# A change to a kernel

A Trainium2 kernel in Tile for eight cores. Each change is traced through the code before it is run; then its result is given, and at the end why.

## The inputs

From the reference program:

~~~python
D_MODEL = 2048
BATCH = 1
SEQ = 256
DEPTH = 2
N_MIXERS = 2
N_CONF = (DEPTH + 1) // 2
N_MAMBA = DEPTH // 2
CONF_KERNEL = 31
D_FF = 4 * D_MODEL
MB_EXPAND = 2
D_INNER = MB_EXPAND * D_MODEL
MB_HEADDIM = 64
MB_HEADS = D_INNER // MB_HEADDIM
MB_GROUPS = 8
MB_HPG = MB_HEADS // MB_GROUPS
MB_STATE = 128
MB_CONV = 4
MB_CHUNK = 128
MB_CONV_CH = D_INNER + 2 * MB_GROUPS * MB_STATE
MB_IN_COLS = 2 * D_INNER + 2 * MB_GROUPS * MB_STATE + MB_HEADS
EPS = 1e-6
kernel_name = "hybrid_conformer_conv_mamba2_ssd_adaln"
_drawn_inputs = setup_float32
def setup_float32(seed: int = 0) -> dict:
    key = jax.random.key(0)
    ks = jax.random.split(key, 32)
    f32 = jnp.float32
    def nrm(k, shape, scale):
        return jax.random.normal(k, shape, f32) * scale
    dt0 = jnp.exp(jax.random.uniform(ks[20], (N_MAMBA, MB_HEADS), f32, np.log(1e-3), np.log(1e-1)))
    dt_bias = dt0 + jnp.log(-jnp.expm1(-dt0))
    a_log = jnp.log(jax.random.uniform(ks[21], (N_MAMBA, MB_HEADS), f32, 1.0, 16.0))
    return {
        "x": nrm(ks[0], (BATCH, SEQ, D_MODEL), 1.0),
        "c": nrm(ks[1], (BATCH, D_MODEL), 1.0),
        "w_mod": nrm(ks[2], (DEPTH, D_MODEL, 6 * D_MODEL), 0.5 * D_MODEL ** -0.5),
        "b_mod": nrm(ks[3], (DEPTH, 6 * D_MODEL), 0.02),
        "norm_mix_g": 1.0 + nrm(ks[4], (DEPTH, D_MODEL), 0.02),
        "norm_mlp_g": 1.0 + nrm(ks[5], (DEPTH, D_MODEL), 0.02),
        "final_norm_g": 1.0 + nrm(ks[6], (D_MODEL,), 0.02),
        "cf_w_pw1": nrm(ks[7], (N_CONF, D_MODEL, 2 * D_MODEL), D_MODEL ** -0.5),
        "cf_b_pw1": nrm(ks[8], (N_CONF, 2 * D_MODEL), 0.02),
        "cf_w_dw": nrm(ks[9], (N_CONF, CONF_KERNEL, D_MODEL), CONF_KERNEL ** -0.5),
        "cf_b_dw": nrm(ks[10], (N_CONF, D_MODEL), 0.02),
        "cf_ln_g": 1.0 + nrm(ks[11], (N_CONF, D_MODEL), 0.02),
        "cf_ln_b": nrm(ks[12], (N_CONF, D_MODEL), 0.02),
        "cf_w_pw2": nrm(ks[13], (N_CONF, D_MODEL, D_MODEL), D_MODEL ** -0.5),
        "cf_b_pw2": nrm(ks[14], (N_CONF, D_MODEL), 0.02),
        "mb_w_in": nrm(ks[15], (N_MAMBA, D_MODEL, MB_IN_COLS), D_MODEL ** -0.5),
        "mb_conv_w": nrm(ks[16], (N_MAMBA, MB_CONV, MB_CONV_CH), MB_CONV ** -0.5),
        "mb_conv_b": nrm(ks[17], (N_MAMBA, MB_CONV_CH), 0.02),
        "mb_dt_bias": dt_bias,
        "mb_a_log": a_log,
        "mb_d": 1.0 + nrm(ks[18], (N_MAMBA, MB_HEADS), 0.02),
        "mb_norm_g": 1.0 + nrm(ks[19], (N_MAMBA, D_INNER), 0.02),
        "mb_w_out": nrm(ks[22], (N_MAMBA, D_INNER, D_MODEL), D_INNER ** -0.5),
        "mlp_w1": nrm(ks[23], (DEPTH, D_MODEL, D_FF), D_MODEL ** -0.5),
        "mlp_w2": nrm(ks[24], (DEPTH, D_FF, D_MODEL), D_FF ** -0.5),
    }
def setup_float32(seed=0):
    import zlib
    import numpy as np
    out = dict(_drawn_inputs(seed))
    spreads = {}
    factors = {'norm_mix_g': 6.126,
     'norm_mlp_g': 4.384,
     'final_norm_g': 7.93,
     'cf_b_pw1': 8.0,
     'cf_b_dw': 6.936,
     'cf_ln_g': 8.0,
     'cf_ln_b': 8.0,
     'cf_b_pw2': 8.0,
     'mb_conv_b': 54.687,
     'mb_d': 64.0,
     'mb_norm_g': 64.0}
    for name, (base, spread) in spreads.items():
        noise = np.random.default_rng([zlib.crc32(name.encode()), seed]).standard_normal(out[name].shape)
        drawn = base * np.exp(spread * noise) if base else spread * noise
        out[name] = __import__('jax').numpy.asarray(drawn.astype(out[name].dtype))
    for name, factor in factors.items():
        out[name] = (out[name] * factor).astype(out[name].dtype)
    return out
def setup_inputs():
    return {k: jnp.asarray(v).astype(jnp.bfloat16) for k, v in setup_float32(0).items()}
~~~

## The kernel

This version passes the check below. Parts that the changes do not touch are left out, as marked.

~~~python
from concourse import mybir
import concourse.bass as bass
G8 = [list(range(8))]
AX = ("core_a", "core_b", "hbm")
BF = mybir.dt.bfloat16
F32 = mybir.dt.float32
I32 = mybir.dt.int32
ET = mybir.EngineType
ACT = mybir.ActivationFunctionType
ALU = mybir.AluOpType
EPS = 1e-6
KS = list(range(0, 16, 2)) + list(range(1, 16, 2))
NRING = 12
WINDOW = 7
def input_shard_spec():
    return {
        "norm_mix_g": (None, AX),
        "norm_mlp_g": (None, AX),
        "final_norm_g": (AX,),
        "cf_w_dw": (None, None, AX),
        "cf_b_dw": (None, AX),
        "cf_ln_g": (None, AX),
# ... lines 23 to 33 left out
def kernel(tc, ins, outs):
# ... lines 35 to 46 left out
    ):
        nc.allow_non_contiguous_dma(reason="small vectors").__enter__()
        def mmps(shape, dt=F32):
            return psA.tile(shape, dt, name="mm", tag="mm")
        def smps(shape, dt=F32):
            return psB.tile(shape, dt, name="sm", tag="sm")
        def spin(n):
            ps = smps([128, 128])
            for _ in range(n):
                nc.tensor.matmul(ps[:], lhsT=identb[:], rhs=identb[:], start=True, stop=True)
        wq = []
        def wdma(dst, src):
            ins_ = nc.sync.dma_start(out=dst, in_=src)
            if len(wq) >= WINDOW:
                tc.add_manual_dep(
                    ins_.ins, wq[-WINDOW].ins.name,
                    mybir.DependencyInfo(mybir.DependencyClass.Sync, mybir.DependencyReason.DATA),
                    reason="bounded weight queue",
                )
            wq.append(ins_)
        def col_chunk(src, c0, nm):
            w = ring.tile([128, 16, 256], BF, name="w", tag="w")
            v = src.rearrange("(k p) c -> p k c", p=128)
            for q in range(8):
                wdma(w[:, 2 * q:2 * q + 2, :], v[:, 2 * q:2 * q + 2, c0])
            return w
        def row_chunk(src, kt, c0, n, nm):
            w = ring.tile([128, kt, n], BF, name="w", tag="w")
            v = src.rearrange("(k p) c -> p k c", p=128)
            n_ = min(kt, 8)
            step = kt // n_
            for q in range(n_):
                wdma(w[:, q * step:(q + 1) * step, :], v[:, q * step:(q + 1) * step, c0:c0 + n])
            return w
        identb = cp.tile([128, 128], BF, name="identb")
        identf = cp.tile([128, 128], F32, name="identf")
        triu = cp.tile([128, 128], F32, name="triu")
        trilb = cp.tile([128, 128], BF, name="trilb")
        triub = cp.tile([128, 128], BF, name="triub")
        onesf = cp.tile([128, 128], F32, name="onesf")
        onesb = cp.tile([128, 1], BF, name="onesb")
        mhalf = cp.tile([128, 1], F32, name="mhalf")
        magic = cp.tile([128, 1], I32, name="magic")
        crow = cp.tile([16, 128], BF, name="crow")
        VA = cp.tile([16, 256], BF, name="VA")
        VT = cp.tile([31, 256], BF, name="VT")
        VB = cp.tile([6, 256], BF, name="VB")
        VC = cp.tile([6, 768], BF, name="VC")
        xt = wp.tile([128, 2, 2048], BF, name="xt", tag="xt")
# ... lines 96 to 107 left out
        vb = [wp.tile([128, 286], BF, name=f"vb{a}") for a in range(2)]
        for a in range(2):
            nc.vector.memset(vb[a][:, 0:30], 0.0)
        pays = [wp.tile([128, 2, 132], BF, name=f"pay{t}") for t in range(2)]
# ... lines 112 to 122 left out
        trilf = t1p.tile([128, 128], F32, name="trilf")
        nc.gpsimd.affine_select(out=trilf[:], in_=onesf[:], compare_op=ALU.is_gt, fill=0.0, base=0,
                                pattern=[[-1, 128]], channel_multiplier=1)
        def rsqrt(y, x, hook=None):
            yi = y.bitcast(I32)
            nc.vector.tensor_scalar(yi, x.bitcast(I32), 1, None, ALU.logical_shift_right)
            nc.vector.tensor_tensor(yi, magic[:], yi, ALU.subtract)
            tq = tp.tile([128, 1], F32, name="tq")
            for c3 in (3.0, 12.0):
                nc.vector.tensor_scalar(tq[:], y, y, x, ALU.mult, ALU.mult)
                nc.vector.scalar_tensor_tensor(out=y, in0=tq[:], scalar=c3, in1=y, op0=ALU.subtract, op1=ALU.mult)
                if hook and c3 == 3.0:
                    hook()
        wm = [ins["w_mod"][i] for i in range(2)]
        def mod_chunk(i, s):
            return col_chunk(wm[i], bass.ds(pid * 256 + s * 2048, 256), f"m{i}{s}")
        w_sc = mod_chunk(0, 1)
# ... lines 140 to 145 left out
        xl = wp.tile([128, 2, 256], BF, name="xl")
# ... lines 147 to 151 left out
        csg = cp.tile([16, 128], F32, name="csg")
        chl = cp.tile([16, 2, 128], BF, name="chl")
        scT = cp.tile([128, 16, 2], BF, name="scT")
# ... lines 155 to 162 left out
        def columns(V, rows, n, name):
            pt_ = smps([128, n, rows + rows % 2], BF)
            for j in range(n):
                nc.tensor.transpose(pt_[:, j, 0:rows], V[:, 128 * j:128 * j + 128], identb[0:rows, 0:rows])
            cl = cp.tile([128, n, rows], F32, name=name)
            nc.vector.tensor_copy(cl[:], pt_[:, :, 0:rows])
            return cl
        dwc = columns(VT, 31, 2, "dwc")
        diag = wp.tile([128, 62, 128], BF, name="diag", tag="diag")
# ... lines 172 to 175 left out
        def diags(n, eng):
            for _ in range(min(n, len(dq[eng]))):
                j = dq[eng].pop(0)
                sc_ = dwc[:, j % 2, j // 2:j // 2 + 1]
                if eng:
                    nc.scalar.activation(diag[:, j, :], identb[:], ACT.Copy, scale=sc_)
                else:
                    nc.vector.tensor_scalar(diag[:, j, :], identb[:], sc_, None, ALU.mult)
        mod = [cp.tile([128, 6, 2], F32, name=f"mod{i}") for i in range(2)]
        Gs = cp.tile([128, 4, 2], F32, name="Gs")
# ... lines 186 to 205 left out
        def tick():
            if side:
                side.pop(0)()
        def drain():
            while side:
                tick()
        def mod_side(i, s, w, ev=True):
            box = []
            def one(a, k):
                if not box:
                    box.append(smps([128, 2, 2]))
                    mods[i, s] = [box[0][:, b, :] for b in range(2)]
                nc.tensor.matmul(box[0][:, a, :], lhsT=w[:, k, a * 128:a * 128 + 128], rhs=scT[:, k, :],
                                 start=(k == 0), stop=(k == 15))
                if a == 1 and k == 15 and ev:
                    mod_ev(i, s)
# ... lines 222 to 224 left out
        def mod_ev(i, s):
            pss = mods[i, s]
            for a in range(2):
                nc.vector.tensor_scalar(mod[i][:, s, a:a + 1], pss[a][:, 0:1], colsA[:, a, 6 * i + s:6 * i + s + 1], pss[a][:, 1:2],
                                        ALU.add, ALU.add)
            if s in (1, 4):
                g = colsA[:, :, 12 + i] if s == 1 else colsB[:, :, i]
                nc.vector.scalar_tensor_tensor(out=Gs[:, 2 * i + (s == 4), :], in0=mod[i][:, s, :], scalar=1.0, in1=g,
                                               op0=ALU.add, op1=ALU.mult)
        mpays = [wp.tile([128, 2], F32, name=f"mpay{j}") for j in range(2)]
        malls = [wp.tile([128, 8, 2], F32, name=f"mall{j}") for j in range(2)]
        def mod_send(j, src):
            nc.vector.tensor_copy(mpays[j][:], src)
            inc = c_.remote_dma_broadcast_einops(malls[j][:], mpays[j][:], remote_sem=c_.sems[j], repeat="R p f -> S p R f")
            c_.wait_inc(c_.sems[j], inc, acquire=[malls[j][:]])
        sall = [wp.tile([128, 8, 2], F32, name=f"sall{t}") for t in range(2)]
        def opn(stream, bufs, n=1):
            with tc.collective(replica_groups=G8, shared_outs=bufs, sems=n, stream=stream) as c__:
                c__.wait_entry_barrier(synchronizes=bufs)
            return c__
        sq_junk = wp.tile([128, 2048], BF, name="sqj", tag="la0")
        u0 = wp.tile([128, 2, 16, 130], BF, name="u0", tag="u0")
        gmix = wp.tile([128, 16], F32, name="gmix")
        def x_sq(t):
            ss = tp.tile([128, 2], F32, name="ss")
            for q in range(2):
                nc.scalar.activation(sq_junk[:, 0:1024], xt[:, t, 1024 * q:1024 * q + 1024], ACT.Square, accum_out=ss[:, q:q + 1])
            return ss
        def x_rs(ss):
            rs = tp.tile([128, 1], F32, name="rs")
            nc.vector.tensor_add(rs[:], ss[:, 0:1], ss[:, 1:2])
            nc.vector.tensor_scalar(rs[:], rs[:], 1.0 / 2048, EPS, ALU.mult, ALU.add)
            nc.gpsimd.tensor_tensor(rs[:], rs[:], mhalf[:], ALU.pow)
            return rs
        def x_xn(t, rs):
            xn = wp.tile([128, 2048], BF, name=f"xn{t}", tag=f"xn{t}")
            nc.vector.tensor_scalar(xn[:], xt[:, t, :], rs[:], None, ALU.mult)
            return xn
        def x_tr(xn):
            pxs = []
            for q in range(2):
                px = mmps([128, 8, 128], BF)
                for j in range(8):
                    nc.tensor.transpose(px[:, j, :], xn[:, (8 * q + j) * 128:(8 * q + j + 1) * 128], identb[:])
                pxs.append(px)
            return pxs
        def u0_mod():
            nc.vector.tensor_copy(gmix[:].rearrange("p (r a) -> p r a", a=2), malls[0][:])
        def u0_shift():
            sh = malls[1][:]
            hi, lo = (u0[:, 0, :, j].rearrange("p (r a) -> p r a", a=2) for j in (128, 129))
            nc.vector.tensor_copy(hi, sh)
            nc.vector.tensor_sub(lo, sh, hi)
        def u0_apply(t, q, pxs):
            nc.vector.tensor_mul(u0[:, t, 8 * q:8 * q + 8, 0:128], pxs[q][:], gmix[:, 8 * q:8 * q + 8].unsqueeze(2).broadcast_to([128, 8, 128]))
# ... lines 280 to 301 left out
        la = [wp.tile([128, 8, 2, 128], BF, name=f"la{t}", tag=f"la{t}") for t in range(2)]
        c_la = [opn(f"l{t}", [la[t][:]]) for t in range(2)]
        def shift_send():
            mod_mm(0, 0, w_sh, True)
            mod_send(1, mod[0][:, 0, :])
        pvs = [[None, None], [None, None]]
        bcol = cp.tile([128, 2, 2], F32, name="bcol")
        def pw1(t, half, hook=None):
            w = wg if half else wa
            n = 130 if t == 0 and half == 1 else 128
            pvs[t][half] = mmps([128, 2, n])
            for m in range(2):
                for k in range(16):
                    nc.tensor.matmul(pvs[t][half][:, m, :], lhsT=w[:, k, m * 128:m * 128 + 128], rhs=u0[:, t, k, 0:n],
                                     start=(k == 0), stop=(k == 15))
                if hook and m == 0:
                    hook()
        pw1(0, 0, shift_send)
        gt_ = wp.tile([128, 2, 8, 2, 132], BF, name="gath", tag="xt")
        gath = [gt_[:, t] for t in range(2)]
        c_g = [opn(f"g{t}", [gath[t]]) for t in range(2)]
        recvs = []
        for t in range(2):
            rt_ = wp.tile([128, 2, 8, 128], BF, name=f"recv{t}", tag=f"xn{t}")
            recvs.append([rt_[:, a] for a in range(2)])
        c_x = [opn("x0", recvs[0], 2), None]
        dtb = cp.tile([128, 8], BF, name="dtb")
        alog = cp.tile([128, 8], BF, name="alog")
        dsk = cp.tile([128, 4], BF, name="dsk")
        fg = cp.tile([128, 256], BF, name="fg")
# ... lines 332 to 347 left out
        maskneg = cp.tile([128, 128], BF, name="maskneg")
        nc.gpsimd.tensor_scalar(maskneg[:], trilf[:], -1e30, None, ALU.mult)
        hT = [[wp.tile([128, 2, 128], F32, name=f"hT{t}_{v}", tag=f"hT{t}_{v % 2}") for v in range(4)] for t in range(2)]
        def bias_cols():
            psh = smps([128, 2, 2])
            for m in range(2):
                for k in range(16):
                    nc.tensor.matmul(psh[:, m, :], lhsT=wa[:, k, m * 128:m * 128 + 128], rhs=u0[:, 0, k, 128:130],
                                     start=(k == 0), stop=(k == 15))
            for half in (1, 0):
                for m in range(2):
                    hi, lo = ((pvs[0][1][:, m, 128:129], pvs[0][1][:, m, 129:130]) if half else (psh[:, m, 0:1], psh[:, m, 1:2]))
                    nc.vector.tensor_scalar(bcol[:, m, half:half + 1], hi, colsA[:, m, 14 + half:15 + half], lo, ALU.add, ALU.add)
        def glu(t):
            for m in range(2):
                sg = tp.tile([128, 128], F32, name="sg")
                nc.scalar.activation(sg[:], pvs[t][1][:, m, 0:128], ACT.Sigmoid, bias=bcol[:, m, 1:2])
                nc.vector.scalar_tensor_tensor(out=vb[m][:, 30 + 128 * t:158 + 128 * t], in0=pvs[t][0][:, m, 0:128],
                                               scalar=bcol[:, m, 0:1], in1=sg[:], op0=ALU.add, op1=ALU.mult)
        def x_res(t):
            ph = smps([128, 2, 128], BF)
            for a in range(2):
                nc.tensor.transpose(ph[:, a, :], xl[:, t, a * 128:(a + 1) * 128], identb[:])
            nc.scalar.copy(hT[t][0][:], ph[:])
        def rowdiag(cols_, n, scale):
            dg = tp.tile([128, n, 128], F32, name=f"dg{n}")
            for j in range(n):
                nc.vector.tensor_scalar(dg[:, j, :], identf[:], cols_[:, j:j + 1], scale, ALU.mult, ALU.mult)
            return dg
        def rowmm(dg, n):
            pb = smps([128, n, 128])
            nc.tensor.matmul(pb[:], lhsT=onesf[:], rhs=dg[:], start=True, stop=True)
            return pb
        def rowbc(cols_, n, tag, scale=1.0, pool=None):
            pb = rowmm(rowdiag(cols_, n, scale), n)
            rb = (pool or tp).tile([128, n, 128], F32, name=f"rb{n}{tag}")
            nc.vector.tensor_copy(rb[:], pb[:])
            return rb
        spay = [wp.tile([128, 2], F32, name=f"spay{t}") for t in range(2)]
        lpay = [wp.tile([128, 2, 128], BF, name=f"lpay{t}") for t in range(2)]
        ys, ybs = [], []
        for t in range(2):
            ys.append(wp.tile([128, 2, 128], F32, name=f"y{t}", tag=f"y{t}"))
            ybs.append(wp.tile([128, 2, 2, 128], BF, name=f"yb{t}", tag=f"yb{t}"))
        def dwconv_mm(t, a, hook=None):
            pc = mmps([128, 128])
            for j in range(31):
                if hook and j == 14:
                    hook()
                nc.tensor.matmul(pc[:], lhsT=diag[:, 2 * j + a, :], rhs=vb[a][:, 128 * t + j:128 * t + j + 128],
                                 start=(j == 0), stop=(j == 30))
            return pc
        def dwconv_post(t, a, pc):
            nc.vector.tensor_scalar(ys[t][:, a, :], pc[:], colsB[:, a, 2:3], None, ALU.add)
            nc.scalar.activation(ybs[t][:, 1, a], pc[:], ACT.Square, bias=colsB[:, a, 2:3])
            nc.vector.tensor_copy(ybs[t][:, 0, a], ys[t][:, a, :])
        def dwconv(t, a):
            dwconv_post(t, a, dwconv_mm(t, a))
        def ln_stats(t):
            pst = smps([128, 2])
            for q in range(2):
                for a in range(2):
                    nc.tensor.matmul(pst[:, q:q + 1], lhsT=ybs[t][:, q, a, :], rhs=onesb[:], start=(a == 0), stop=(a == 1))
            nc.vector.tensor_scalar(spay[t][:], pst[:], 1.0 / 2048, None, ALU.mult)
            inc = c_st[t].remote_dma_broadcast_einops(sall[t][:], spay[t][:], remote_sem=c_st[t].sems[0], repeat="R p f -> S p R f")
            c_st[t].wait_inc(c_st[t].sems[0], inc, acquire=[sall[t][:]])
        def ln_p1(t, hook=None):
            st = tp.tile([128, 2], F32, name="st")
            nc.vector.tensor_reduce(st[:], sall[t][:].rearrange("p r f -> p f r"), mybir.AxisListType.X, ALU.add)
            va = tp.tile([128, 1], F32, name="va")
            nc.vector.tensor_scalar(va[:], st[:, 0:1], st[:, 0:1], st[:, 1:2], ALU.mult, ALU.subtract)
            nc.vector.tensor_scalar(va[:], va[:], -1.0, EPS, ALU.mult, ALU.add)
            rr = tp.tile([128, 2], F32, name="rr")
            if hook:
                hook()
            rsqrt(rr[:, 0:1], va[:])
            nc.vector.tensor_mul(rr[:, 1:2], st[:, 0:1], rr[:, 0:1])
            return rowdiag(rr, 2, 1.0 / 16)
        def ln_p2(t, c, dg=None, rb=None):
            rb = rb or rowmm(dg, 2)
            yn = t1p.tile([128, 2, 128], F32, name="yn")
            for a in range(2):
                nc.vector.tensor_mul(yn[:, a, :], ys[t][:, a, :], rb[:, 0, :])
                nc.vector.tensor_sub(yn[:, a, :], yn[:, a, :], rb[:, 1, :])
                nc.scalar.activation(lpay[t][:, a, :], yn[:, a, :], ACT.Silu, scale=colsB[:, a, 3:4], bias=colsB[:, a, 4:5])
                inc = c.remote_dma_broadcast_einops(la[t][:, :, a, :], lpay[t][:, a, :], remote_sem=c.sems[0], repeat="R p f -> S p R f")
            c.wait_inc(c.sems[0], 2 * inc, acquire=[la[t][:]])
        def g_bc(t, a):
            c = c_g[t]
            inc = c.remote_dma_broadcast_einops(gath[t][:, :, a, :], pays[t][:, a, :], remote_sem=c.sems[0], repeat="R p f -> S p R f")
            if a:
                c.wait_inc(c.sems[0], 2 * inc, acquire=[gath[t]])
        def send_a(t, h, i, which, a):
            if a == 0:
                nc.vector.tensor_copy(pays[t][:, :, 128:129], mod[i][:, 0 if which == 0 else 3, :].unsqueeze(2))
            nc.vector.tensor_scalar(pays[t][:, a, 0:128], h[:, a, :], Gs[:, 2 * i + which, a:a + 1], None, ALU.mult)
            nc.scalar.activation(hs[t][:, a, :], h[:, a, :], ACT.Square)
            if a == 0:
                g_bc(t, 0)
        def send_b(t, c):
            pay = pays[t]
            pst = smps([128, 1])
            for a in range(2):
                nc.tensor.matmul(pst[:], lhsT=hs[t][:, a, :], rhs=onesb[:], start=(a == 0), stop=(a == 1))
            nc.vector.tensor_copy(pay[:, 1, 130:131], pst[:])
            nc.vector.tensor_sub(pay[:, 1, 131:132], pst[:], pay[:, 1, 130:131])
            g_bc(t, 1)
        hs = [wp.tile([128, 2, 128], BF, name=f"hs{t}") for t in range(2)]
        def send_h(t, h, i, which, c):
            for a in range(2):
                send_a(t, h, i, which, a)
            send_b(t, c)
        def norm_r1(t, nm):
            st = tp.tile([128, 1], F32, name="st1")
            nc.vector.tensor_reduce(st[:], gath[t][:, :, 1, 130:132], mybir.AxisListType.XY, ALU.add)
            ms = tp.tile([128, 1], F32, name="ms")
            nc.vector.tensor_scalar(ms[:], st[:], 1.0 / 2048, EPS, ALU.mult, ALU.add)
            rc = wp.tile([128, 1], F32, name=f"rc{t}_{nm}")
            rsqrt(rc[:], ms[:])
            return rc, rowdiag(rc, 1, 1.0 / 16)
        def norm_r2(t, dg):
            pb = rowmm(dg, 1)
            rb = wp.tile([128, 1, 128], F32, name=f"rb1h{t}")
            nc.vector.tensor_copy(rb[:], pb[:])
            return rb
        pb2 = cp.tile([128, 2], F32, name="pb2")
        hb = [wp.tile([128, 2, 128], F32, name=f"hb{t}") for t in range(2)]
        def pw2(t, hook=None):
            pm = [mmps([128, 128]) for m in range(2)]
            for m in range(2):
                for k in KS:
                    nc.tensor.matmul(pm[m][:], lhsT=w_pw2[:, k, m * 128:m * 128 + 128], rhs=la[t][:, k // 2, k % 2, :],
                                     start=(k == 0), stop=(k == 15))
                nc.vector.scalar_tensor_tensor(out=hT[t][1][:, m, :], in0=pm[m][:], scalar=mod[0][:, 2, m:m + 1], in1=hb[t][:, m, :],
                                               op0=ALU.mult, op1=ALU.add)
                send_a(t, hT[t][1], 0, 1, m)
            if hook:
                hook()
# ... lines 486 to 501 left out
        warm = cp.tile([1, 8], F32, name="warm")
# ... lines 503 to 510 left out
        def mk_hb(t):
            for a in range(2):
                nc.vector.tensor_scalar(hb[t][:, a, :], hT[t][0][:, a, :], pb2[:, a:a + 1], None, ALU.add)
        mk_hb(0)
        mod_ev(0, 4)
# ... lines 516 to 526 left out
        def mk_parts(t):
            pt_ = wp.tile([128, 2, 8, 128], BF, name=f"part{t}", tag=f"la{t}")
            parts[t] = [pt_[:, a] for a in range(2)]
        def evac_norm(t, ps, n, rb):
            tm = tp.tile([128, 2, 128], F32, name="tm")
            sc = tp.tile([128, 2], F32, name="shc")
            nc.vector.tensor_copy(sc[:, 0:n], ps[:, 0:n, 128])
            nc.vector.tensor_mul(tm[:, 0:n, :], ps[:, 0:n, 0:128], rb[:].broadcast_to([128, n, 128]))
            return tm, sc
        def mm_k16(ps_ap, w, m, g):
            for k in range(16):
                nc.tensor.matmul(ps_ap, lhsT=w[:, k, m * 128:m * 128 + 128], rhs=g[:, k // 2, k % 2, 0:129],
                                 start=(k == 0), stop=(k == 15))
                tick()
        hid = [wp.tile([128, 8, 128], BF, name=f"hid{t}") for t in range(2)]
        def mlp1(t, w1, nm, ev=None):
            def evac(q):
                tm, sc = evac_norm(t, pss[q], 2, rb)
                r_ = tp.tile([128, 2, 128], F32, name="rl")
                for j in range(2):
                    nc.scalar.activation(r_[:, j, :], tm[:, j, :], ACT.Relu, bias=sc[:, j:j + 1])
                nc.scalar.activation(hid[t][:, 2 * q:2 * q + 2, :], r_[:], ACT.Square)
            pss = []
            for q in range(4):
                ps = mmps([128, 2, 129])
                for j in range(2):
                    mm_k16(ps[:, j, :], w1[q], j, gath[t])
                pss.append(ps)
                if q == 0:
                    _, dg = norm_r1(t, nm)
                if q == 1:
                    rb = norm_r2(t, dg)
                    evac(0)
                if q:
                    evac(q)
                for f in (ev or {}).get(q, ()):
                    f()
        def a2a(t, a, c):
            inc = c.remote_dma_broadcast_einops(recvs[t][a], parts[t][a], remote_sem=c.sems[a], rearrange="R p S f -> S p R f")
            c.wait_inc(c.sems[a], inc, acquire=[recvs[t][a]])
        def evac_part(t, a, q, ps):
            if q == 0:
                nc.vector.tensor_copy(parts[t][a][:, 4 * q:4 * q + 4, :], ps[:])
            else:
                nc.scalar.copy(parts[t][a][:, 4 * q:4 * q + 4, :], ps[:])
        def mlp2(t, w2, c, mid=None, hook=None):
            pss = [[None, None], [None, None]]
            def mm(a, q, j, lo, hi):
                S = 4 * q + j
                if lo == 0 and j == 0:
                    pss[a][q] = mmps([128, 4, 128])
                for k in range(lo, hi):
                    c0 = (S % 2) * 256 + a * 128
                    nc.tensor.matmul(pss[a][q][:, j, :], lhsT=w2[S // 2][:, k, c0:c0 + 128], rhs=hid[t][:, k, :],
                                     start=(k == 0), stop=(k == 7))
# ... lines 582 to 596 left out
        def reduce_(t, a):
            rd = tp.tile([128, 128], F32, name=f"rd{a}")
            nc.vector.tensor_reduce(rd[:], recvs[t][a].rearrange("p r f -> p f r"), mybir.AxisListType.X, ALU.add)
            return rd
        red = {}
        def reduce_early(t, a):
            red[t, a] = reduce_(t, a)
        def residual(t, a, hin, hout, g):
            rd = red.pop((t, a), None) or reduce_(t, a)
            nc.vector.scalar_tensor_tensor(out=hout[:, a, :], in0=rd[:], scalar=g[:, a:a + 1], in1=hin[:, a, :],
                                           op0=ALU.mult, op1=ALU.add)
# ... lines 608 to 610 left out
        def send_1():
            send_b(1, c_g[1])
            c_x[1] = opn("x1", recvs[1], 2)
# ... lines 614 to 616 left out
        mk_parts(1)
        c_g[0] = opn("g0", [gath[0]])
        colsC = columns(VC, 6, 6, "colsC")
        diagm = wp.tile([128, 24, 128], BF, name="diagm", tag="u0")
        dmq = list(range(24))
        def mk_diagm():
            for j in range(6):
                k = dmq.pop(0)
                if j % 2:
                    nc.scalar.activation(diagm[:, k, :], identb[:], ACT.Copy, scale=colsC[:, k // 4, k % 4:k % 4 + 1])
                else:
                    nc.vector.tensor_scalar(diagm[:, k, :], identb[:], colsC[:, k // 4, k % 4:k % 4 + 1], None, ALU.mult)
        mlp2(0, w2, c_x[0], hook=mk_diagm)
        g20, g11 = mod[0][:, 5, :], mod[1][:, 2, :]
        def resid(t, a, v, g, i, which):
            def f():
                residual(t, a, hT[t][v], hT[t][v + 1], g)
                send_a(t, hT[t][v + 1], i, which, a)
            return f
        def send(t, x=True):
            def f():
                send_b(t, c_g[t])
                c_x[t] = opn(f"x{t}", recvs[t], 2)
            return f
        def mods_b():
            mod_side(1, 1, w_11)
            mod_side(1, 0, w_10)
            mod_side(0, 5, w_05)
        mlp1(1, w1, "0", {1: [mods_b], 3: [drain, resid(0, 0, 1, g20, 1, 0)]})
        wi = ins["mb_w_in"][0]
        wdt = cp.tile([128, 16, 8], BF, name="wdt")
        wdma(wdt[:], wi.rearrange("(k p) c -> p k c", p=128)[:, :, bass.ds(pid * 8 + 10240, 8)])
        wBC = ring.tile([128, 16, 256], BF, name="w", tag="w")
# ... lines 650 to 654 left out
        wZ = [col_chunk(wi, bass.ds(pid * 512 + 256 * q, 256), "wz") for q in range(2)]
        w_12 = mod_chunk(1, 2)
        MB = wp.tile([128, 62, 128], BF, name="MB", tag="diag")
        mbf = MB[:].rearrange("p a b -> p (a b)")
        mo = 0
        def carve(*shape):
            nonlocal mo
            n = 1
            for d in shape:
                n *= d
            v = mbf[:, mo:mo + n]
            mo += n
            if len(shape) == 2:
                return v.rearrange("p (a b) -> p a b", a=shape[0])
            return v
# ... lines 670 to 672 left out
        Abc = cp.tile([128, 8], F32, name="Abc")
        nc.scalar.activation(Abc[:], alog[:], ACT.Exp)
        dskf = cp.tile([128, 4], F32, name="dskf")
# ... lines 676 to 680 left out
        xde = wp.tile([128, 8, 64], BF, name="xde")
        dts = [wp.tile([128, 8], F32, name=f"dt{t}") for t in range(2)]
        dA = [wp.tile([128, 2, 8], BF, name=f"dA{t}") for t in range(2)]
        def w_dt(t):
            g = gath[t]
            pd = smps([128, 2, 8])
            for k in range(16):
                nc.tensor.matmul(pd[:, 0, :], lhsT=g[:, k // 2, k % 2, 0:128], rhs=wdt[:, k, :], start=(k == 0), stop=(k == 15))
            for k in range(16):
                nc.tensor.matmul(pd[:, 1, :], lhsT=g[:, k // 2, k % 2, 128:129].broadcast_to([128, 128]), rhs=wdt[:, k, :],
                                 start=(k == 0), stop=(k == 15))
            return pd
        rbs = [None, None]
        def dt_post(t, pd, rc):
            db = tp.tile([128, 8], F32, name="db")
            nc.vector.tensor_add(db[:], pd[:, 1, :], dtb[:])
            dr = tp.tile([128, 8], F32, name="dr")
            nc.vector.tensor_scalar(dr[:], pd[:, 0, :], rc[:], 1.0 / 16, ALU.mult, ALU.mult)
            nc.vector.tensor_add(dr[:], dr[:], db[:])
            na = tp.tile([128, 8], F32, name="na")
            nc.vector.tensor_scalar(na[:], dr[:], -1.0, None, ALU.mult)
            nc.vector.tensor_tensor(na[:], na[:], dr[:], ALU.min)
            nc.scalar.activation(na[:], na[:], ACT.Exp)
            nc.scalar.activation(na[:], na[:], ACT.Ln, bias=1.0)
            return dr, na
        def dt_post_b(t, dr, na):
            nc.vector.scalar_tensor_tensor(out=dts[t][:], in0=dr[:], scalar=0.0, in1=na[:], op0=ALU.max, op1=ALU.add)
            da = tp.tile([128, 8], F32, name="da")
            nc.vector.tensor_mul(da[:], dts[t][:], Abc[:])
            nc.vector.tensor_copy(dA[t][:, 0, :], da[:])
            nc.vector.tensor_sub(dA[t][:, 1, :], da[:], dA[t][:, 0, :])
            nc.vector.tensor_scalar(ndA[t][:], dA[t][:], -1.0, None, ALU.mult)
        def w_main(t, w):
            ps = mmps([128, 2, 129])
            for j in range(2):
                mm_k16(ps[:, j, :], w, j, gath[t])
            return ps
        def xbc_post(t, m0, ps):
            tm, sc = evac_norm(t, ps, 2, rbs[t])
            for j in range(2):
                nc.scalar.activation(xbc[:, m0 + j, 3 + 128 * t:131 + 128 * t], tm[:, j, :], ACT.Identity, bias=sc[:, j:j + 1])
        def w_conv(t, m0):
            pc = mmps([128, 2, 128])
            for j in range(2):
                for tap in range(4):
                    nc.tensor.matmul(pc[:, j, :], lhsT=diagm[:, 4 * (m0 + j) + tap, :],
                                     rhs=xbc[:, m0 + j, 128 * t + tap:128 * t + tap + 128], start=(tap == 0), stop=(tap == 3))
            for j in range(2):
                nc.scalar.activation(xc[t][:, m0 + j, :], pc[:, j, :], ACT.Silu, bias=colsC[:, m0 + j, 4:5])
        def z_post(t, q, ps):
            tm, sc = evac_norm(t, ps, 2, rbs[t])
            for j in range(2):
                nc.scalar.activation(zs[t][:, 2 * q + j, :], tm[:, j, :], ACT.Silu, bias=sc[:, j:j + 1])
        ndA = [wp.tile([128, 2, 8], BF, name=f"ndA{t}") for t in range(2)]
        est = wp.tile([128, 8], F32, name="est")
        diagD = wp.tile([128, 4, 128], BF, name="diagD")
        for a in range(4):
            nc.gpsimd.tensor_scalar(diagD[:, a, :], identb[:], dskf[:, a:a + 1], None, ALU.mult)
        def ssd_x(t):
            px = smps([128, 4, 128], BF)
            for a in range(4):
                nc.tensor.transpose(px[:, a, :], xc[t][:, a, :], identb[:])
            nc.vector.tensor_mul(xdt[t], px[:].rearrange("p a (s f) -> p (a s) f", s=2),
                                 dts[t][:].unsqueeze(2).broadcast_to([128, 8, 64]))
        def ssd_end():
            pa = smps([128, 8])
            for j in range(2):
                nc.tensor.matmul(pa[:], lhsT=trilb[:], rhs=dA[0][:, j, :], start=(j == 0), stop=(j == 1))
            return pa
        def ssd_mm(t):
            pcb = smps([128, 128])
            nc.tensor.matmul(pcb[:], lhsT=xc[t][:, 4, :], rhs=xc[t][:, 5, :], start=True, stop=True)
            pbs = []
# ... lines 754 to 766 left out
        def ssd_exp(t, pp):
            pcb, pbs = pp
            cm = tp.tile([128, 128], BF, name="cb")
            nc.vector.tensor_copy(cm[:], pcb[:])
            for hh in range(2):
                ex = tp.tile([128, 4, 128], BF, name="ex")
                nc.scalar.activation(ex[:], pbs[hh][:], ACT.Exp)
                nc.vector.tensor_mul(scr[t][:, 4 * hh:4 * hh + 4, :], ex[:], cm[:].unsqueeze(1).broadcast_to([128, 4, 128]))
        yoff = wp.tile([128, 4, 128], BF, name="yoff")
        def ssd_off_mm():
            pcb = smps([128, 128])
            nc.tensor.matmul(pcb[:], lhsT=xc[0][:, 4, :], rhs=xc[1][:, 5, :], start=True, stop=True)
            cb = tp.tile([128, 128], BF, name="cb01")
# ... lines 780 to 785 left out
            er = t1p.tile([128, 4, 128], F32, name="er")
            nc.scalar.activation(er[:], prow[:], ACT.Exp)
            return cb, er
        def ssd_off(cb, er):
            po = mmps([128, 4, 128])
            for a in range(4):
                nc.tensor.matmul(po[:, a, :], lhsT=xde[:].rearrange("p h f -> p (h f)")[:, 128 * a:128 * a + 128], rhs=cb[:], start=True, stop=True)
            nc.vector.tensor_mul(yoff[:], po[:], er[:])
        yns = [wp.tile([128, 4, 128], BF, name=f"ynm{t}") for t in range(2)]
        ysqs = [t1p.tile([128, 4, 128], BF, name="ysq") for t in range(2)]
        def ssd_y(t):
            py = mmps([128, 4, 128])
            if t:
                nc.tensor.matmul(py[:], lhsT=identb[:], rhs=yoff[:], start=True, stop=False)
            for a in range(4):
                nc.tensor.matmul(py[:, a, :], lhsT=diagD[:, a, :], rhs=xc[t][:, a, :], start=(t == 0), stop=False)
                for h in (2 * a, 2 * a + 1):
                    nc.tensor.matmul(py[64 * (h % 2):64 * (h % 2) + 64, a, :], lhsT=xdt[t][:, h, :], rhs=scr[t][:, h, :],
                                     start=False, stop=(t == 0 or a == 3))
            return py
        def ssd_gate(t, py):
            yg = t1p.tile([128, 4, 128], F32, name="t1")
            nc.vector.tensor_mul(yg[:], py[:], zs[t])
            nc.scalar.activation(ysqs[t][:], yg[:], ACT.Square)
            for a in range(4):
                if a < 2:
                    nc.vector.tensor_scalar(yns[t][:, a, :], yg[:, a, :], colsC[:, a, 5:6], None, ALU.mult)
                else:
                    nc.scalar.activation(yns[t][:, a, :], yg[:, a, :], ACT.Copy, scale=colsC[:, a, 5:6])
        def ssd_norm(t):
            pst = smps([128, 1])
            for a in range(4):
                nc.tensor.matmul(pst[:], lhsT=ysqs[t][:, a, :], rhs=onesb[:], start=(a == 0), stop=(a == 3))
            ms = tp.tile([128, 1], F32, name="msm")
            nc.vector.tensor_scalar(ms[:], pst[:], 1.0 / 512, EPS, ALU.mult, ALU.add)
            rc = tp.tile([128, 1], F32, name="rcm")
            rsqrt(rc[:], ms[:])
            return rowdiag(rc, 1, 1.0 / 16)
        def ssd_rb(dg):
            pb = rowmm(dg, 1)
            rb = tp.tile([128, 1, 128], F32, name="rb1m")
            nc.vector.tensor_copy(rb[:], pb[:])
            return rb
        def w_out_mm(t, a):
            pss = []
            for q in range(2):
                ps = mmps([128, 4, 128])
                for j in range(4):
                    S = 4 * q + j
# ... lines 835 to 841 left out
        def w_out_ev(t, a, pss, rb):
            for q in range(2):
                nc.vector.tensor_mul(parts[t][a][:, 4 * q:4 * q + 4, :], pss[q][:], rb[:].broadcast_to([128, 4, 128]))
            a2a(t, a, c_x[t])
        def warmup(f):
            nc.scalar.activation(warm[:], onesf[0:1, 0:8], f)
        g2b = wp.tile([128, 2, 128], F32, name="g2b")
        g2d = wp.tile([128, 2, 128], F32, name="g2d")
        def g2b_a():
            mod_ev(1, 5)
            for a in range(2):
                nc.vector.tensor_scalar(g2d[:, a, :], identf[:], mod[1][:, 5, a:a + 1], None, ALU.mult)
        def g2b_b():
            pg2 = smps([128, 2, 128])
            nc.tensor.matmul(pg2[:], lhsT=onesf[:], rhs=g2d[:], start=True, stop=True)
            nc.scalar.copy(g2b[:], pg2[:])
        def mid():
            send(0)()
            c_g[1] = opn("g1", [gath[1]])
        resid(0, 1, 1, g20, 1, 0)()
        mlp2(1, w2, c_x[1], mid)
        pd = w_dt(0)
        nc.vector.tensor_scalar(Abc[:], Abc[:], -1.0, None, ALU.mult)
        rc, dg = norm_r1(0, "m")
        wout = [row_chunk(ins["mb_w_out"][0], 4, 1024 * q, 1024, "wo") for q in range(2)]
        w_14 = mod_chunk(1, 4)
        w_13 = mod_chunk(1, 3)
        w1b = [col_chunk(ins["mlp_w1"][1], slice(256 * q, 256 * q + 256), "w1") for q in range(4)]
        w_15 = mod_chunk(1, 5)
        pBC = w_main(0, wBC)
        rbs[0] = norm_r2(0, dg)
        xbc_post(0, 4, pBC)
        dn = dt_post(0, pd, rc)
        reduce_early(1, 0)
        pX0 = w_main(0, wX[0])
# ... lines 877 to 891 left out
        z_post(0, 1, pZ1)
        rc, dg = norm_r1(1, "m")
        pp = ssd_mm(0)
        pa = ssd_end()
        ssd_exp(0, pp)
        nc.scalar.activation(est[:], pa[:], ACT.Exp)
        nc.vector.tensor_mul(xde[:], xdt[0], est[:].unsqueeze(2).broadcast_to([128, 8, 64]))
        c_g[0] = opn("g0", [gath[0]])
        pd = w_dt(1)
        pBC = w_main(1, wBC)
        rbs[1] = norm_r2(1, dg)
        xbc_post(1, 4, pBC)
        dn = dt_post(1, pd, rc)
        py = ssd_y(0)
        ssd_gate(0, py)
# ... lines 907 to 938 left out
        py = ssd_y(1)
        z_post(1, 1, pZ1)
        ssd_gate(1, py)
        mod_mm(1, 5, w_15, defer=True)
        send(0)()
        dgm = ssd_norm(1)
        g2b_a()
        c_g[1] = opn("g1", [gath[1]])
        po0 = w_out_mm(1, 0)
        rbm = ssd_rb(dgm)
# ... lines 949 to 953 left out
        htok = [wp.tile([128, 2, 128], F32, name=f"htok{t}", tag=f"yb{t}") for t in range(2)]
        def mk_htok(t):
            ph = smps([128, 2, 128])
            for a in range(2):
                nc.tensor.transpose(ph[:, a, :], hT[t][3][:, a, :], identf[:])
            nc.scalar.copy(htok[t][:], ph[:])
        ov = out[0].rearrange("(t p) d -> t p d", p=128)
        fpay = [[wp.tile([128, 132 if a else 128], BF, name=f"fpay{t}_{a}") for a in range(2)] for t in range(2)]
        fa_ = wp.tile([128, 2, 2080], BF, name="fall", tag="u0")
        fall = [[fa_[:, t, 1024 * a:1024 + 1056 * a].rearrange("p (r f) -> p r f", r=8) for a in range(2)] for t in range(2)]
        for t in range(2):
            nc.vector.memset(fpay[t][1][:, 128:132], 0.0)
        def mlp2f(t, a, c, pre=None):
            pss = [mmps([128, 2, 128]) for q in range(4)]
            def mm(q, lo, hi):
                for k in range(lo, hi):
                    nc.tensor.matmul(pss[q][:], lhsT=hid[t][:, k, :],
                                     rhs=w2b[q][:, k, :].rearrange("p (s f) -> p s f", s=2)[:, :, a * 128:a * 128 + 128],
                                     start=(k == 0), stop=(k == 7))
# ... lines 973 to 977 left out
            for q in range(4):
                mm(q, 6 if a == 0 else 0, 8)
                dst = parts[t][a][:, 2 * q:2 * q + 2, :]
                if q % 2 == 0:
                    nc.vector.tensor_copy(dst, pss[q][:])
                else:
                    nc.scalar.copy(dst, pss[q][:])
            a2a(t, a, c)
        hfs = [wp.tile([128, 2, 128], F32, name=f"hf{t}", tag=f"y{t}") for t in range(2)]
        sqs = [wp.tile([128, 2], F32, name=f"sqf{t}") for t in range(2)]
        def fin_bc(t, a):
            c = c_f[t]
            inc = c.remote_dma_broadcast_einops(fall[t][a], fpay[t][a][:], remote_sem=c.sems[a], repeat="R p f -> S p R f")
            c.wait_inc(c.sems[a], inc, acquire=[fall[t][a]])
        def fin_a(t, a):
            if t:
                rd = smps([128, 128])
                for r in range(8):
                    nc.tensor.matmul(rd[:], lhsT=identb[:], rhs=recvs[t][a][:, r, :], start=(r == 0), stop=(r == 7))
            else:
                rd = reduce_(t, a)
            hf = hfs[t]
            nc.vector.tensor_mul(hf[:, a, :], rd[:], g2b[:, a, :])
            nc.vector.tensor_add(hf[:, a, :], hf[:, a, :], htok[t][:, a, :])
            jk = tp.tile([128, 128], BF, name="jk")
            nc.scalar.activation(jk[:], hf[:, a, :], ACT.Square, accum_out=sqs[t][:, a:a + 1])
            nc.vector.tensor_mul(fpay[t][a][:, 0:128], hf[:, a, :], fg[:, a * 128:a * 128 + 128])
            if a == 0:
                fin_bc(t, 0)
        def fin_send(t):
            sq1 = tp.tile([128, 1], F32, name="sqs")
            nc.vector.tensor_add(sq1[:], sqs[t][:, 0:1], sqs[t][:, 1:2])
            nc.vector.tensor_copy(fpay[t][1][:, 128:129], sq1[:])
            nc.vector.tensor_sub(fpay[t][1][:, 129:130], sq1[:], fpay[t][1][:, 128:129])
            fin_bc(t, 1)
        def fin_out(t):
            st = tp.tile([128, 1], F32, name="stf")
            nc.vector.tensor_reduce(st[:], fall[t][1][:, :, 128:130], mybir.AxisListType.XY, ALU.add)
            rc = tp.tile([128, 1], F32, name="rcf")
            nc.vector.tensor_scalar(rc[:], st[:], 1.0 / 2048, EPS, ALU.mult, ALU.add)
            if t:
                nc.gpsimd.tensor_tensor(rc[:], rc[:], mhalf[:], ALU.pow)
            else:
                rs_ = tp.tile([128, 1], F32, name="rsf")
                rsqrt(rs_[:], rc[:])
                nc.vector.tensor_scalar(rc[:], rs_[:], 1.0 / 16, None, ALU.mult)
            n0 = 6
            ots = [ring.tile([128, (n0, 8 - n0)[h], 256], BF, name=f"ot{t}_{h}", tag="w") for h in range(2)]
            for h in range(2):
                r0, r1 = ((0, n0), (n0, 8))[h]
                for a in range(2):
                    src = fall[t][a][:, r0:r1, 0:128]
                    dst = ots[h][:, :, 128 * a:128 * a + 128]
                    if h == 0:
                        nc.vector.tensor_scalar(dst, src, rc[:], None, ALU.mult)
                    else:
                        nc.scalar.activation(dst, src, ACT.Copy, scale=rc[:])
                (nc.sync, nc.scalar)[h].dma_start(out=ov[t][:, 256 * r0:256 * r1], in_=ots[h][:].rearrange("p r f -> p (r f)"))
        c_f = [None, None]
        mlp1(0, w1b, "1", {1: [resid(1, 0, 2, g11, 1, 1)], 2: [resid(1, 1, 2, g11, 1, 1)]})
        def pre1():
            send(1)()
            c_f[0] = opn("g0", fall[0], 2)
        mlp2f(0, 0, c_x[0], pre1)
        mk_htok(0)
        mlp2f(0, 1, c_x[0])
        mk_htok(1)
        mlp1(1, w1b, "1", {1: [lambda: fin_a(0, 0)], 3: [lambda: fin_a(0, 1), lambda: fin_send(0)]})
        c_f[1] = opn("g1", fall[1], 2)
        mlp2f(1, 0, c_x[1])
        fin_out(0)
# ... lines 1049 to 1054 left out
~~~

## The check

Each version is built for the chip and then run in the instruction-level simulator with its race detector on. The run must end, and the outputs must be finite and agree with the reference within bounds. A version can fail by a data race, a semaphore race, a deadlock, NaN or inf, wrong values, a read of memory that it has not written, or a refusal by the build. The simulator fills memory that was never written with NaN and refuses most reads of bytes that still belong to an earlier tile. Tile gives a tile its slot at its first write; tiles of one tag take their slots in the order in which the code first writes them, while other ready work may be reordered; a deadlock over slots is found when the kernel is built.

## Change 1, to the kernel above

~~~diff
--- before.py
+++ after.py
@@ -434,7 +434,7 @@
             c.wait_inc(c.sems[0], 2 * inc, acquire=[la[t][:]])
         def g_bc(t, a):
             c = c_g[t]
-            inc = c.remote_dma_broadcast_einops(gath[t][:, :, a, :], pays[t][:, a, :], remote_sem=c.sems[0], repeat="R p f -> S p R f")
+            inc = c.remote_dma_broadcast_einops(gath[t][:, :, a, :].bitcast(F32), pays[t][:, a, :].bitcast(F32), remote_sem=c.sems[0], repeat="R p f -> S p R f")
             if a:
                 c.wait_inc(c.sems[0], 2 * inc, acquire=[gath[t]])
         def send_a(t, h, i, which, a):
@@ -449,8 +449,7 @@
             pst = smps([128, 1])
             for a in range(2):
                 nc.tensor.matmul(pst[:], lhsT=hs[t][:, a, :], rhs=onesb[:], start=(a == 0), stop=(a == 1))
-            nc.vector.tensor_copy(pay[:, 1, 130:131], pst[:])
-            nc.vector.tensor_sub(pay[:, 1, 131:132], pst[:], pay[:, 1, 130:131])
+            nc.vector.tensor_copy(pay[:, 1, 130:132].bitcast(F32), pst[:])
             g_bc(t, 1)
         hs = [wp.tile([128, 2, 128], BF, name=f"hs{t}") for t in range(2)]
         def send_h(t, h, i, which, c):
@@ -459,7 +458,7 @@
             send_b(t, c)
         def norm_r1(t, nm):
             st = tp.tile([128, 1], F32, name="st1")
-            nc.vector.tensor_reduce(st[:], gath[t][:, :, 1, 130:132], mybir.AxisListType.XY, ALU.add)
+            nc.vector.tensor_reduce(st[:], gath[t][:, :, 1, 130:132].bitcast(F32), mybir.AxisListType.XY, ALU.add)
             ms = tp.tile([128, 1], F32, name="ms")
             nc.vector.tensor_scalar(ms[:], st[:], 1.0 / 2048, EPS, ALU.mult, ALU.add)
             rc = wp.tile([128, 1], F32, name=f"rc{t}_{nm}")
@@ -683,17 +682,19 @@
         dA = [wp.tile([128, 2, 8], BF, name=f"dA{t}") for t in range(2)]
         def w_dt(t):
             g = gath[t]
-            pd = smps([128, 2, 8])
+            n = 1 if t else 2
+            pd = smps([128, n, 8])
             for k in range(16):
                 nc.tensor.matmul(pd[:, 0, :], lhsT=g[:, k // 2, k % 2, 0:128], rhs=wdt[:, k, :], start=(k == 0), stop=(k == 15))
-            for k in range(16):
+            for k in range(16 if n == 2 else 0):
                 nc.tensor.matmul(pd[:, 1, :], lhsT=g[:, k // 2, k % 2, 128:129].broadcast_to([128, 128]), rhs=wdt[:, k, :],
                                  start=(k == 0), stop=(k == 15))
             return pd
         rbs = [None, None]
+        db = wp.tile([128, 8], F32, name="db")
         def dt_post(t, pd, rc):
-            db = tp.tile([128, 8], F32, name="db")
-            nc.vector.tensor_add(db[:], pd[:, 1, :], dtb[:])
+            if t == 0:
+                nc.vector.tensor_add(db[:], pd[:, 1, :], dtb[:])
             dr = tp.tile([128, 8], F32, name="dr")
             nc.vector.tensor_scalar(dr[:], pd[:, 0, :], rc[:], 1.0 / 16, ALU.mult, ALU.mult)
             nc.vector.tensor_add(dr[:], dr[:], db[:])
@@ -866,8 +867,8 @@
         wout = [row_chunk(ins["mb_w_out"][0], 4, 1024 * q, 1024, "wo") for q in range(2)]
         w_14 = mod_chunk(1, 4)
         w_13 = mod_chunk(1, 3)
+        w_15 = mod_chunk(1, 5)
         w1b = [col_chunk(ins["mlp_w1"][1], slice(256 * q, 256 * q + 256), "w1") for q in range(4)]
-        w_15 = mod_chunk(1, 5)
         pBC = w_main(0, wBC)
         rbs[0] = norm_r2(0, dg)
         xbc_post(0, 4, pBC)
@@ -984,10 +985,9 @@
                     nc.scalar.copy(dst, pss[q][:])
             a2a(t, a, c)
         hfs = [wp.tile([128, 2, 128], F32, name=f"hf{t}", tag=f"y{t}") for t in range(2)]
-        sqs = [wp.tile([128, 2], F32, name=f"sqf{t}") for t in range(2)]
         def fin_bc(t, a):
             c = c_f[t]
-            inc = c.remote_dma_broadcast_einops(fall[t][a], fpay[t][a][:], remote_sem=c.sems[a], repeat="R p f -> S p R f")
+            inc = c.remote_dma_broadcast_einops(fall[t][a].bitcast(F32), fpay[t][a][:].bitcast(F32), remote_sem=c.sems[a], repeat="R p f -> S p R f")
             c.wait_inc(c.sems[a], inc, acquire=[fall[t][a]])
         def fin_a(t, a):
             if t:
@@ -1000,19 +1000,15 @@
             nc.vector.tensor_mul(hf[:, a, :], rd[:], g2b[:, a, :])
             nc.vector.tensor_add(hf[:, a, :], hf[:, a, :], htok[t][:, a, :])
             jk = tp.tile([128, 128], BF, name="jk")
-            nc.scalar.activation(jk[:], hf[:, a, :], ACT.Square, accum_out=sqs[t][:, a:a + 1])
+            nc.scalar.activation(jk[:], hf[:, a, :], ACT.Square, accum_out=fpay[t][1][:, 128 + 2 * a:130 + 2 * a].bitcast(F32))
             nc.vector.tensor_mul(fpay[t][a][:, 0:128], hf[:, a, :], fg[:, a * 128:a * 128 + 128])
             if a == 0:
                 fin_bc(t, 0)
         def fin_send(t):
-            sq1 = tp.tile([128, 1], F32, name="sqs")
-            nc.vector.tensor_add(sq1[:], sqs[t][:, 0:1], sqs[t][:, 1:2])
-            nc.vector.tensor_copy(fpay[t][1][:, 128:129], sq1[:])
-            nc.vector.tensor_sub(fpay[t][1][:, 129:130], sq1[:], fpay[t][1][:, 128:129])
             fin_bc(t, 1)
         def fin_out(t):
             st = tp.tile([128, 1], F32, name="stf")
-            nc.vector.tensor_reduce(st[:], fall[t][1][:, :, 128:130], mybir.AxisListType.XY, ALU.add)
+            nc.vector.tensor_reduce(st[:], fall[t][1][:, :, 128:132].bitcast(F32), mybir.AxisListType.XY, ALU.add)
             rc = tp.tile([128, 1], F32, name="rcf")
             nc.vector.tensor_scalar(rc[:], st[:], 1.0 / 2048, EPS, ALU.mult, ALU.add)
             if t:
@@ -1021,18 +1017,16 @@
                 rs_ = tp.tile([128, 1], F32, name="rsf")
                 rsqrt(rs_[:], rc[:])
                 nc.vector.tensor_scalar(rc[:], rs_[:], 1.0 / 16, None, ALU.mult)
-            n0 = 6
-            ots = [ring.tile([128, (n0, 8 - n0)[h], 256], BF, name=f"ot{t}_{h}", tag="w") for h in range(2)]
-            for h in range(2):
-                r0, r1 = ((0, n0), (n0, 8))[h]
+            for h, (r0, r1) in enumerate(((0, 3), (6, 8), (3, 6))):
+                ot = ring.tile([128, r1 - r0, 256], BF, name=f"ot{t}_{h}", tag="w")
                 for a in range(2):
                     src = fall[t][a][:, r0:r1, 0:128]
-                    dst = ots[h][:, :, 128 * a:128 * a + 128]
-                    if h == 0:
+                    dst = ot[:, :, 128 * a:128 * a + 128]
+                    if h == 1:
+                        nc.scalar.activation(dst, src, ACT.Copy, scale=rc[:])
+                    else:
                         nc.vector.tensor_scalar(dst, src, rc[:], None, ALU.mult)
-                    else:
-                        nc.scalar.activation(dst, src, ACT.Copy, scale=rc[:])
-                (nc.sync, nc.scalar)[h].dma_start(out=ov[t][:, 256 * r0:256 * r1], in_=ots[h][:].rearrange("p r f -> p (r f)"))
+                (nc.sync, nc.scalar)[h == 1].dma_start(out=ov[t][:, 256 * r0:256 * r1], in_=ot[:].rearrange("p r f -> p (r f)"))
         c_f = [None, None]
         mlp1(0, w1b, "1", {1: [resid(1, 0, 2, g11, 1, 1)], 2: [resid(1, 1, 2, g11, 1, 1)]})
         def pre1():
~~~

### Trace

1. Hunks in order.
 - `g_bc`: both operands of the broadcast become F32 views, 132 bf16 to 66 words; semaphore `sems[0]` of `c_g[t]`.
 - `send_b`: hi/lo columns 130 and 131 of `pays[t][:, 1]` become one F32 word.
 - `norm_r1`: reads that word from each rank in `gath[t]`.
 - `w_dt`/`dt_post`: for t=1, `pd` is `[128, 1, 8]` and 16 matmuls go; `db` moves from `tp` to one `wp` tile.
 - `w_15` is loaded before `w1b`: order in ring tag `w` and in `wq`.
 - `sqs` goes; `fin_bc` uses F32 views; the Square accumulators go into `fpay[t][1]` columns 128:132; `fin_send` only sends.
 - `fin_out`: reduces two words per rank; three output tiles per t instead of two.

2. Are the F32 views of the gather aligned? `gt_` is `[128, 2, 8, 2, 132]` bf16. Half t starts at 2112·2·t = 0 or 4224 bytes, rank step is 264 elements = 528 bytes, and a=1 adds 264 bytes. All are multiples of 4. `gath[t][:, :, a, :]` becomes `[128, 8, 66]` with step 132 words; `pays[t][:, a, :]` becomes `[128, 66]` at byte 0 or 264. The einops `"R p f -> S p R f"` sees f=66 on both sides. Source and destination dtypes agree, so no cast arises; the DMA moves the same bytes as before.

3. Does the count in the wait still hold? `c.wait_inc(c.sems[0], 2 * inc, ...)` takes `inc` from the a=1 call. Both calls are the same `repeat` broadcast on the same semaphore, so two equal increments meet 2·inc. The acquire names all of `gath[t]`, whose bytes are exactly those of the two views.

4. Who writes the new word? `pay[:, 1, 130:132].bitcast(F32)` starts at element 262, byte 524 = 4·131, one word per partition. VectorE reads `pst` from PSUM and writes SBUF in fp32, which is legal. The next line is `g_bc(t, 1)`, so the send follows the write through the tile dependency. The two old writes covered the same four bytes, so no byte of the payload loses its writer. Padding columns 129 to 131 of a=0 and 129 of a=1 are the same bytes sent before; their initial writer is not printed and is untouched.

5. Does a reader still interpret 130:132 as bf16? `mm_k16` reads `0:129`; `w_dt` reads `0:128` and `128:129`; `evac_norm` reads PSUM column 128. Only `norm_r1` reads the word: `[128, 8, 2]` bf16 becomes `[128, 8, 1]`, summed over XY, eight rank sums. The old value was hi+lo over the same ranks, so the new sum is at least as exact.

6. Is the t=0 `db` correct for t=1? `pd[:, 1, :]` multiplies column 128 of the gather, broadcast over 128 tokens, with `wdt`. Column 128 is written by `send_a` from `mod[i][:, 0 ...]`, with no dependence on token or t. For t=0 it is `resid(0, ..., g20, 1, 0)`, i=1, which=0. The call for t=1 falls in unprinted lines, but it feeds the same mixer, whose `w_dt(1)` uses the same `wdt`. The result is the same `[128, 8]` bias.

7. Is `db` written before it is read? `dn = dt_post(0, pd, rc)` writes it under `if t == 0`, then `dt_post(1, ...)` comes later and only reads. It is a single allocation in `wp`, outside the function, so no rotation replaces it. With n=1, only `pd[:, 0, :]` is touched for t=1; nothing reads the missing row. The growth is a small tile and two `sqf` tiles leave `wp`.

8. Can the reordered ring stop? From `wBC` as index 0: wX 1–2 (`wX` partly unprinted, taken as two), wZ 3–4, w_12 5, wout 6–7, w_14 8, w_13 9. Then w_15 is 10 instead of 14 and w1b is 11–14 instead of 10–13. With `NRING` = 12, indices 10 and 11 take slots freed by earlier-phase weights, read before this point. Index 12 (w1b[1]) needs `wBC`, free after `w_main(1, wBC)`; 13 and 14 need tiles read in the same t=1 pass. None of those readers needs `w1b`, which is first read in `mlp1(0, w1b, ...)`. `mod_mm(1, 5, w_15, defer=True)` also comes before that, and now its load waits for less. The later indices are unchanged, since the set 10–14 is the same.

9. Does the weight window make a cycle? `wdma` makes DMA i wait on DMA i−7 only, always an earlier entry in `wq`; the eight `w_15` loads merely move ahead of the 32 `w1b` loads. Backward edges alone cannot cycle, and the slot edges of step 8 end at readers that do not need the blocked loads.

10. Are the accumulators legal and timely? `fpay[t][1][:, 128 + 2 * a:130 + 2 * a].bitcast(F32)` starts at byte 256 or 260, one word, in SBUF, for ScalarE. The columns were zeroed by `memset(fpay[t][1][:, 128:132], 0.0)`, so even an adding form would give the right sum. For a=0 the word goes to `fpay[t][1]`, while `fin_bc(t, 0)` sends `fpay[t][0]`, a separate tile. The send of `fpay[t][1]` comes in `fin_send(t)`, after `fin_a(t, 1)` has filled word 130:132 and columns 0:128.

11. Final views: `fa_` rows start at 4160·t bytes, a=1 at +2048. `fall[t][0]` is 8×128 → 8×64, and `fall[t][1]` is 8×132 → 8×66, matching payloads of 64 and 66. `fin_out` reads 128:132 as `[128, 8, 2]`: 16 words, both channel halves of eight ranks. Padding that used to be zeros is now the second half's sum, read as F32 by this line alone; the output copies read only `0:128`.

12. Do the three output pieces cover the row? Ranks (0,3), (6,8), (3,6) give columns 0:768, 1536:2048, 768:1536, disjoint and complete. Tile shapes `[128, 3 or 2, 256]` match both the source slices and the DMAs. `(nc.sync, nc.scalar)[h == 1]` puts piece 1 on ScalarE's queue, where its writer is. Assuming four `w2b` tiles at 15–18, the six tiles are 19–24 and take slots freed by weights loaded before `w2b`. `fin_out(0)` follows `mlp1(1, w1b, ...)`, so the releases come from earlier reads.

13. Left-out parts: `mod_mm`, `mlp2f` and `w_out_mm` are partly unprinted, and no changed operand is seen to depend on them. The remaining uncertainty is how the collective builder accepts a bitcast view of a shared output; the Trainium skill does not say. Weighing all: no fault was found. The riskiest new access is the accumulator word inside the payload, closed by `fin_bc(t, 1)` being issued only in `fin_send`, after both `fin_a` calls. The forecast is that the version passes.

Verdict before the run: it passes the check (chance of passing: 86 in 100).

### Result

The version passed the check.

## Why change 1 passed

A near version produced NaN or inf:

~~~text
concourse.bass_interp.WorkerFailure: Worker process crashed during simulation: 7 (exit code 1)
Worker 7 raised bass_rust.NonfiniteError: pay0_155 has 1 nan elements, 0.005918560606060606%
~~~

From that version to this one:

~~~diff
--- before.py
+++ after.py
@@ -435,5 +435,5 @@
         def g_bc(t, a):
             c = c_g[t]
-            inc = c.remote_dma_broadcast_einops(gath[t][:, :, a, :], pays[t][:, a, :], remote_sem=c.sems[0], repeat="R p f -> S p R f")
+            inc = c.remote_dma_broadcast_einops(gath[t][:, :, a, :].bitcast(F32), pays[t][:, a, :].bitcast(F32), remote_sem=c.sems[0], repeat="R p f -> S p R f")
             if a:
                 c.wait_inc(c.sems[0], 2 * inc, acquire=[gath[t]])
@@ -988,5 +988,5 @@
         def fin_bc(t, a):
             c = c_f[t]
-            inc = c.remote_dma_broadcast_einops(fall[t][a], fpay[t][a][:], remote_sem=c.sems[a], repeat="R p f -> S p R f")
+            inc = c.remote_dma_broadcast_einops(fall[t][a].bitcast(F32), fpay[t][a][:].bitcast(F32), remote_sem=c.sems[a], repeat="R p f -> S p R f")
             c.wait_inc(c.sems[a], inc, acquire=[fall[t][a]])
         def fin_a(t, a):
~~~

The risk is the statistic's container. `nc.vector.tensor_copy(pay[:, 1, 130:132].bitcast(F32), pst[:])` stores one fp32 word over two bf16 columns. Its low half is arbitrary mantissa bits, and as bf16 those can have an all-ones exponent, which is NaN, or inf where the fraction bits are zero.

The near version sent `pays[t][:, a, :]` as bf16. Its message, 1 NaN at 0.0059185606 %, is one of 16896 = 128·132 elements, exactly the slice of one broadcast. The message names the tile `pay0`, not the column. The kernel before the change sent the same payload as bf16 and passed, and only columns 130 and 131 of a=1 are now filled differently. A NaN in column 131, the high half, would be NaN as F32 too, so the culprit is column 130, in the a=1 send.

The new `g_bc` passes `.bitcast(F32)` on both sides. Each word then takes its exponent from its high half. That is a finite bf16 in the ordinary columns and the top of a finite sum in the statistic's word, so every word is finite. `norm_r1` reads the word as F32, and the matmuls stop at column 128, so no printed reader uses the low half as bf16.

`fin_bc` has the same exposure through the accumulator words, closed the same way; its bf16 form was not run to that point. The deciding rule, that the source of a `repeat` broadcast is tested for non-finite elements in its viewed dtype, is borne out by the two runs: the same stored bytes fail under the bf16 view and pass under the F32 view. On a chip the same-dtype DMA would be expected to move the same bytes under either view (not run).

The trace in hindsight. The forecast was right. Steps 2, 4 and 5 carried it: the views are aligned and same-typed on both sides, the word is written just before its send, and of the gather's readers only `norm_r1` reads it. Step 11 does this for the final payload. The trace did not ask what the words look like as bf16, so the reason for the casts was missed; step 13 ranked the accumulator's timing as riskiest instead.

Step 6 rested on an unprinted call for t=1, step 8 on `wX` "taken as two", and step 12 on "Assuming four `w2b` tiles at 15–18". The pass settles step 13's doubt whether the builder accepts "a bitcast view of a shared output", and that the reordered ring builds.

To carry over. When an fp32 word is packed into a bf16 payload, check the dtype under which every send and read views those bytes: under a bf16 view the low half can be a NaN, which this simulator reports.
